# A change to a kernel

A Trainium2 kernel in Tile. Each change is traced through the code before it is run; then its result is given, and at the end why.

## The inputs

From the reference program:

~~~python
D_MODEL = 1024
BATCH = 1
SEQ = 512
DEPTH = 2
DEC_BATCH = 8
DEC_SEQ = 8
PAST_LEN = 256
PAGE_SIZE = 128
BRANCH_WIDTH = D_MODEL // 2
N_BRANCH = 3
S5_WIDTH = BRANCH_WIDTH
S5_GROUP = 16
S5_GROUPS = S5_WIDTH // S5_GROUP
S5_STATE = 64
FOX_HEAD_DIM = 64
FOX_HEADS = BRANCH_WIDTH // FOX_HEAD_DIM
FOX_WIDTH = FOX_HEADS * FOX_HEAD_DIM
Q_BLOCK = 128
SSD_WIDTH = BRANCH_WIDTH
SSD_HEAD_DIM = 64
SSD_HEADS = SSD_WIDTH // SSD_HEAD_DIM
SSD_GROUPS = 2
SSD_STATE = 128
SSD_CONV = 4
SSD_CHUNK = 128
SSD_CONV_DIM = SSD_WIDTH + 2 * SSD_GROUPS * SSD_STATE
D_IN = N_BRANCH * D_MODEL + S5_WIDTH + 3 * FOX_WIDTH + FOX_HEADS + SSD_WIDTH + SSD_CONV_DIM + SSD_HEADS
D_FF = ((8 * D_MODEL // 3 + 127) // 128) * 128
N_EXPERTS = 8
TOP_K = 2
D_FF_EXPERT = D_MODEL
N_DENSE = (DEPTH + 1) // 2
N_MOE = DEPTH // 2
ALPHA = (2 * DEPTH) ** 0.25
BETA = (8 * DEPTH) ** -0.25
LN_EPS = 1e-5
RMS_EPS = 1e-5
kernel_name = 'hybrid_s5_fox_ssd_decoder_step'
~~~

The reference program's inputs, by name, type and shape:

~~~text
x_prompt: float32 [1, 512, 1024]
x_sample: float32 [8, 8, 1024]
cache_k: float32 [2, 20, 128, 8, 64]
cache_v: float32 [2, 20, 128, 8, 64]
cache_logf: float32 [2, 20, 128, 8]
page_table: int32 [8, 2]
state_s5_re: float32 [2, 8, 32, 64]
state_s5_im: float32 [2, 8, 32, 64]
state_conv: float32 [2, 8, 3, 1024]
state_ssd: float32 [2, 8, 8, 64, 128]
w_in: float32 [2, 1024, 6672]
b_gate: float32 [2, 3, 1024]
b_fgate: float32 [2, 8]
s5_lam_re: float32 [2, 32, 64]
s5_lam_im: float32 [2, 32, 64]
s5_log_dt: float32 [2, 32]
s5_b_re: float32 [2, 32, 64, 16]
s5_b_im: float32 [2, 32, 64, 16]
s5_c_re: float32 [2, 32, 16, 64]
s5_c_im: float32 [2, 32, 16, 64]
s5_d: float32 [2, 512]
s5_w_glu: float32 [2, 512, 512]
s5_b_glu: float32 [2, 512]
ssd_conv_w: float32 [2, 4, 1024]
ssd_conv_b: float32 [2, 1024]
ssd_dt_bias: float32 [2, 8]
ssd_a_log: float32 [2, 8]
ssd_d: float32 [2, 8]
ssd_norm_w: float32 [2, 512]
w_branch_s5: float32 [2, 512, 1024]
w_branch_fox: float32 [2, 512, 1024]
w_branch_ssd: float32 [2, 512, 1024]
w_o: float32 [2, 1024, 1024]
ln1_g: float32 [2, 1024]
ln1_b: float32 [2, 1024]
ln2_g: float32 [2, 1024]
ln2_b: float32 [2, 1024]
ffn_w_gate: float32 [1, 1024, 2816]
ffn_w_up: float32 [1, 1024, 2816]
ffn_w_down: float32 [1, 2816, 1024]
moe_w_router: float32 [1, 1024, 8]
moe_b_router: float32 [1, 8]
moe_w_gate: float32 [1, 8, 1024, 1024]
moe_w_up: float32 [1, 8, 1024, 1024]
moe_w_down: float32 [1, 8, 1024, 1024]
~~~

## The kernel

This version passes the check below. Parts that the changes do not touch are left out, as marked.

~~~python
import math
from contextlib import ExitStack, nullcontext
import concourse.bass as bass
import concourse.tile as tile
from concourse import mybir
from concourse._compat import with_exitstack
F32 = mybir.dt.float32
F32R = mybir.dt.float32r
I32 = mybir.dt.int32
U32 = mybir.dt.uint32
AF = mybir.ActivationFunctionType
OP = mybir.AluOpType
AX = mybir.AxisListType
ET = mybir.EngineType
PSUM = bass.MemoryType.PSUM
DRAM = bass.MemoryType.DRAM
P = 128
D = 1024
NP_ = 512
NB, NS = 8, 8
T = NP_ + NB * NS
HF = T // 2
KT = D // P
# ... lines 24 to 26 left out
C_GATE, C_U, C_Q, C_K, C_V, C_FG, C_Z, C_XBC, C_DT = 0, 3072, 3584, 4096, 4608, 5120, 5128, 5640, 6664
DFF = 2816
NE, FE = 8, 1024
CAP = 176
# ... lines 31 to 43 stand in the diff
    act, dve, pool, pe, sp = nc.scalar, nc.vector, nc.gpsimd, nc.tensor, nc.sync
    consts = ctx.enter_context(tc.tile_pool(name="consts", bufs=1))
    wk = ctx.enter_context(tc.tile_pool(name="wk", bufs=2))
    ps = ctx.enter_context(tc.tile_pool(name="ps", bufs=1, space=PSUM))
    dr = ctx.enter_context(tc.tile_pool(name="dr", bufs=1, space=DRAM))
    xx = ctx.enter_context(ExitStack())
# ... lines 50 to 56 stand in the diff
        return U("A", shape, dt, name)
    def SW(name="s"):
        return U("S", [P, 512], F32, name)
    def phase(name, **bufs):
        st_ = ExitStack()
        cur["pool"] = st_.enter_context(tc.tile_pool(name=name, bufs=1, reuse_waits="tile"))
        cur["bufs"] = bufs
        return st_
    def W5(name="w"):
        return U("W", [P, 512], F32, name)
    def V5(name="v"):
        return wk.tile([P, 512], F32, name=name, tag="v5", bufs=4)
    def MM(n=HF, name="mm"):
        return ps.tile([P, 512], F32, name=name, tag="mm", bufs=2)
    def PX(name="px"):
        return ps.tile([P, 512], F32, name=name, tag="px", bufs=2)
    def PA(name="pa"):
        return ps.tile([P, 512], F32, name=name, tag="pa", bufs=1)
    def PF(name="pf"):
        return ps.tile([P, 512], F32, name=name, tag="pf", bufs=2)
    def P5(name="p5"):
        return ps.tile([P, 512], F32, name=name, tag="p5", bufs=1)
    def cp(out, in_):
        return act.activation(out, in_, AF.Copy)
    def mul(e, out, a, b):
        return e.tensor_tensor(out, a, b, op=OP.mult)
# ... lines 83 to 86 left out
    def stt(out, a, s, b, op0, op1):
        dve.scalar_tensor_tensor(out, a, s, b, op0=op0, op1=op1)
# ... lines 89 to 96 left out
    def bc(ap, axis, n):
        u = ap.unsqueeze(axis)
        shp = list(u.shape)
        shp[axis] = n
        return u.to_broadcast(shp)
    def dexp(out, x, n):
        ki_ = wk.tile([P, 80], I32, name="eki", bufs=1)
        f = wk.tile([P, 3, 80], F32, name="ef", bufs=1)
# ... lines 105 to 133 left out
    pidx = consts.tile([P, 1], I32, name="pidx")
    pool.iota(pidx, pattern=[[0, 1]], base=0, channel_multiplier=1)
    pb_i = consts.tile([P, 1], I32, name="pb_i")
    dve.tensor_scalar(pb_i, pidx, 3, None, op0=OP.arith_shift_right)
# ... lines 138 to 182 left out
    dve.tensor_scalar(me_i, pidx, 4, 1, op0=OP.arith_shift_right, op1=OP.bitwise_and)
# ... lines 184 to 193 left out
    sp.dma_start(out=pgt, in_=pt_flat.unsqueeze(0).to_broadcast([P, 16]))
    pgi = []
# ... lines 196 to 198 left out
        dve.tensor_tensor(t, t, pidx.to_broadcast([P, 16]), op=OP.add)
# ... lines 200 to 209 left out
        sp.dma_start(out=xt[:n], in_=src)
    def x_tr(i):
        n = P if i < 4 else 64
        xt = xts[i]
        for k0 in (0, 4):
            pt = (PX, PF)[k0 // 4]("xp")
            pv = pt.rearrange("p (k t) -> p k t", k=4)
            for k in range(4):
                tr(pv[:, k, :n], xt[:n, (k0 + k) * P:(k0 + k + 1) * P], n)
            s = slice(i * P, i * P + n)
            split(xh[:, k0:k0 + 4, s], xl[:, k0:k0 + 4, s], pv[:, :, :n])
# ... lines 221 to 223 left out
    def wload(src, c0, ncol, kt, after=None):
# ... lines 225 to 231 left out
        if after is not None:
            tc.add_manual_dep(i_.ins, after.ins.name, mybir.DependencyInfo(
                mybir.DependencyClass.Sync, mybir.DependencyReason.DATA), reason="gather first")
        return raw
    def wsplit(raw, ncol, kt, e=None):
        w = []
        for a in range(0, kt, 4):
            n = min(4, kt - a)
# ... lines 240 to 245 left out
            if e is None:
# ... lines 247 to 250 left out
            w.append((hi, lo))
        return w
    def mm3(outs, w, kt, x, sls, st=True, sp_=True, m=P):
        for o, s in zip(outs, sls):
            for k in range(kt):
                wh_, wl_ = w[k // 4]
# ... lines 257 to 263 stand in the diff
        for hs in (((0,), (1,)) if by_half else ((0, 1),)):
            for j in range(ncol // P):
                w = wsplit(first.pop(0) if first else wload(src, c0 + j * P, P, kt), P, kt)
                o = [MM()[:, :HF] for h in hs]
                mm3(o, w, kt, x, [HS[h] for h in hs])
# ... lines 269 to 271 left out
    KZ = [dr.tile([4, P, 256], F32, name=f"KZ{l}") for l in range(2)]
    KD = [dr.tile([4, P, 2, 512], F32, name=f"KD{l}") for l in range(2)]
    QD = [dr.tile([4, P, 2, 512], F32, name=f"QD{l}") for l in range(2)]
    VD = [dr.tile([4, P, 512], F32, name=f"VD{l}") for l in range(2)]
    XD = [dr.tile([8, P, T], F32, name=f"XD{l}") for l in range(2)]
    FD = [dr.tile([4, P, T], F32, name=f"FD{l}") for l in range(2)]
    YS = [dr.tile([4, P, T], F32, name=f"YS{l}") for l in range(2)]
    MD = [dr.tile([8, P, T], F32, name=f"MD{l}") for l in range(2)]
    GD = [dr.tile([24, P, T], F32, name=f"GD{l}") for l in range(2)]
    ZD = [dr.tile([4, P, T], F32, name=f"ZD{l}") for l in range(2)]
    CD = [dr.tile([P, 2, 16, 144], F32, name=f"CD{l}") for l in range(2)]
    BD = [dr.tile([P, 16, 2, P], F32, name=f"BD{l}") for l in range(2)]
    UD = [dr.tile([512, 576], F32, name=f"UD{l}") for l in range(2)]
    YD = [dr.tile([512, 576], F32, name=f"YD{l}") for l in range(2)]
    CTD = [dr.tile([8, 512], F32, name=f"CTD{l}") for l in range(2)]
    a8 = [consts.tile([P, 2, 8, 16], F32, name=f"a8{l}") for l in range(2)]
    def cmul(e, orr, oi, ar, ai, br_, bi, t):
        mul(e, orr, ar, br_)
        mul(e, t, ai, bi)
        sub(e, orr, orr, t)
# ... lines 292 to 298 stand in the diff
        for i, nm in enumerate(("s5_lam_re", "s5_lam_im")):
            sp.dma_start(out=lam[:, i, :].rearrange("p (a n) -> p a n", a=2),
                         in_=A[nm][l].rearrange("(a g) n -> g a n", a=2))
        ldt = wk.tile([P, 16], F32, name="ldt", bufs=1)
        for a in range(2):
            sp.dma_start(out=ldt[a * 64:(a + 1) * 64],
                         in_=A["s5_log_dt"][l, a * 16:(a + 1) * 16].unsqueeze(0).to_broadcast([64, 16]))
        dq = wk.tile([P, 4], F32, name="dq", bufs=1)
        dl = lamt[:4, 256:384]
# ... lines 308 to 320 stand in the diff
        bb = s5b[:, 0:512].rearrange("p (i g c) -> p i g c", i=2, g=16)
        cc = s5b[:, 512:1024].rearrange("p (i g c) -> p i g c", i=2, g=16)
        lr, li, dt, th, mag, kf, r, rc, wv, sn, cs, ar, ai, nr, den, qr, qi, t1 = [sm[:, i] for i in range(18)]
# ... lines 324 to 330 left out
        ki = wk.tile([P, 16], I32, name="ki", bufs=1)
# ... lines 332 to 337 left out
        stt(r, kf, -c1, th, OP.mult, OP.add)
        stt(r, kf, -c2, r, OP.mult, OP.add)
        stt(r, kf, -c3, r, OP.mult, OP.add)
        lim = 3.1415925
        for src, off, dst in ((r, 0.0, sn), (r, math.pi / 2, cs)):
# ... lines 343 to 367 left out
        def powers(t, i1):
            tmp = wk.tile([P, 4, 16], F32, name="ptmp", bufs=1)
            for s, n in ((1, 1), (2, 2), (4, 4)):
                o = i1 + s
                m = lambda q: bc(t[:, q, i1 + s - 1, :], 1, n)
                v = lambda q: t[:, q, i1:i1 + n, :]
                cmul(e, t[:, 0, o:o + n, :], t[:, 1, o:o + n, :], m(0), m(1), v(0), v(1), tmp[:, :n])
# ... lines 375 to 390 stand in the diff
        cp(s5b[:, 512:1024], pt)
        bbd = []
        for i in range(2):
            t_ = V5("bbd").rearrange("p (g a c) -> p g a c", g=16, a=2)
            pool.memset(t_, 0.0)
# ... lines 396 to 408 stand in the diff
            mul(en, o0, cr, pr_)
            mul(en, t_, ci, pi_)
            sub(en, o0, o0, t_)
            mul(en, o1, cr, pi_)
            mul(en, t_, ci, pr_)
            stt(o1, o1, -1.0, t_, OP.mult, OP.subtract)
# ... lines 415 to 421 stand in the diff
                    tr(pt[:, g * P:(g + 1) * P], bm[:, i, g].rearrange("p s c -> p (s c)"), P)
                cp(bo[:, :, i, :], pt.rearrange("p (g c) -> p g c", g=4))
            pool.dma_start(out=BD[l][:, gs], in_=bo)
            pt = P5()
            for g in range(4):
                for i in range(2):
                    pe.matmul(pt[g * 32:(g + 1) * 32, 0:P], lhsT=bbd[i][:, q * 4 + g].rearrange("p a c -> p (a c)"),
                              rhs=ca[:, i, g, 0:8].rearrange("p t c -> p (t c)"), start=(i == 0), stop=(i == 1))
            kz = wk.tile([P, HF], F32, name="kz", tag="v288", bufs=4)
            pool.memset(kz[:, 0:P], 0.0)
# ... lines 432 to 437 stand in the diff
            for s in range(8):
                act.dma_start(out=uc[a][s * 16:(s + 1) * 16],
                              in_=UD[l].rearrange("(g c) (s k) -> s c g k", c=16, s=8)[7 - s, :, a * 16:(a + 1) * 16])
        V = [UA([P, 16, 73], name=f"V{i}") for i in range(2)]
        s5s = V5("s5s")
        s5f = V5("s5f")
        vs = [s5s[:, i * P:(i + 1) * P].rearrange("p (g b) -> p g b", g=16) for i in range(2)]
        h0 = [s5s[:, (2 + i) * P:(3 + i) * P] for i in range(2)]
        for i, nm in enumerate(("state_s5_re", "state_s5_im")):
            sh = wk.tile([P, HF], F32, name="sh", tag="v288", bufs=4)[:, 0:P]
            for a in range(2):
                act.dma_start(out=sh[:, a * 64:(a + 1) * 64],
                              in_=A[nm][l].rearrange("b (a g) n -> a b g n", a=2)[a])
# ... lines 451 to 455 left out
        for q in range(4):
            bm = UA([P, 4, 2, P], name="bmu")
            act.dma_start(out=bm, in_=BD[l][:, q * 4:q * 4 + 4])
            for i in range(2):
                pt = P5()
                pv = pt[:, :288].rearrange("p (g k) -> p g k", g=4)
# ... lines 462 to 495 left out
        for b in range(1, 8):
            C = [bc(V[i][:, :, 8 + b * 8], 2, 7) for i in range(2)]
# ... lines 498 to 531 left out
        for q in range(4):
# ... lines 533 to 540 left out
            for a in range(2):
                tu = tus[:, a:8:2]
                pt = P5()
                pv = pt[:, :288].rearrange("p (g k) -> p g k", g=4)
# ... lines 545 to 548 left out
                yv = yg[a][:, q * 4:q * 4 + 4, :]
# ... lines 550 to 598 left out
    def load_params(l):
        params_dma(l)
        params_tr(l)
    def params_dma(l):
        prow[l] = rows = V5("prow")[:104, 0:P]
        for nm, r0, n in (("b_gate", R_BG, 24), ("ln1_g", R_L1G, 8), ("ln1_b", R_L1B, 8), ("ln2_g", R_L2G, 8),
                          ("ln2_b", R_L2B, 8), ("ssd_conv_w", R_CW, 32), ("ssd_conv_b", R_CB, 8),
                          ("s5_b_glu", R_GLU, 4), ("ssd_norm_w", R_NW, 4)):
            s = A[nm][l]
            if len(s.shape) == 2:
                s = s.rearrange("a b -> (a b)")
            sp.dma_start(out=rows[r0:r0 + n], in_=s.rearrange("(r c) -> r c", c=P))
        for i, nm in enumerate(("b_fgate", "ssd_dt_bias", "ssd_a_log", "ssd_d")):
            sp.dma_start(out=tokp[l][:, i * 8:(i + 1) * 8], in_=A[nm][l].unsqueeze(0).to_broadcast([P, 8]))
    def params_tr(l):
        rows = prow[l]
        pt = PX()
        tr(pt[:, :104], rows, 104)
        cp(prm[l], pt[:, :104])
        dve.tensor_scalar(prm[l][:, R_BG:R_BG + 24], prm[l][:, R_BG:R_BG + 24], 0.5, None, op0=OP.mult)
        dve.tensor_scalar(prm[l][:, R_CW:R_CB + 8], prm[l][:, R_CW:R_CB + 8], 0.5, None, op0=OP.mult)
        dve.tensor_scalar(prm[l][:, R_NW:R_NW + 4], prm[l][:, R_NW:R_NW + 4], 0.5, None, op0=OP.mult)
# ... lines 621 to 627 stand in the diff
            if h == 0:
                us[j] = wk.tile([P, 8, 72], F32, name="us", tag="xp", bufs=4)
            ov = o.rearrange("p (k s) -> p s k", s=8)
            for a, b, k0 in (((0, 36, 8),), ((0, 28, 44), (28, 36, 0)))[h]:
                cp(us[j][:, :, k0:k0 + b - a], ov[:, :, a:b])
            if h == 1:
                i_ = pool.dma_start(out=UD[l][j * P:(j + 1) * P].rearrange("p (s k) -> p s k", s=8), in_=us[j])
                if j == 0:
                    S["late"] = i_
            for at, f in hooks:
                if (j, h) == at:
                    f()
        colblocks(A["w_in"][l], C_U, 512, 8, X, ev_u, by_half=True, first=first)
    def mixer(l):
        w_in = A["w_in"][l]
        raw = wload_fd(w_in)
        w = wsplit(raw, 16, 8)
        fd = wk.tile([16, T], F32, name="fd", tag="xp", bufs=4)
        o = [MM()[:16, :HF] for h in range(2)]
        mm3(o, w, 8, X, HS, m=16)
        for h in range(2):
            cp(fd[:, HS[h]], o[h])
        pt = PX()
        pv = pt[:, :80].rearrange("p (i c) -> p i c", c=16)
# ... lines 652 to 675 left out
        stt(ss[:, 2], ss[:, 2], 2.0, ss[:, 0], OP.mult, OP.mult)
        lf1 = lf.rearrange("p i a h -> p (i a h)")
        stt(lf1, lf1, 0.0, ss[:, 2], OP.max, OP.add)
# ... lines 679 to 681 left out
        S["lf"] = lf
        cs8 = wk.tile([P, 8, 24], F32, name="cs8", bufs=1)
        pt = PX()
        for j0 in (0, 4):
            cst = W5("cst")
            act.dma_start(out=cst[:24], in_=A["state_conv"][l].rearrange("b j c -> (b j) c")[:, j0 * P:j0 * P + 512])
            for j in range(4):
                tr(pt[:, (j0 + j) * 24:(j0 + j + 1) * 24], cst[:24, j * P:(j + 1) * P], 24)
        cp(cs8.rearrange("p a b -> p (a b)"), pt[:, :192])
# ... lines 691 to 700 stand in the diff
        fillers(l)
        y5 = s5_glu(l, *sg)
        yv = hilo(y5)
        fill_z(l, 4 - NZ[l], NZ[l])
        merge5(l, yv)
    def dense(src, c0, kt, x, hs=(0, 1)):
        w = wsplit(wload(src, c0, P, kt), P, kt)
        o = [MM()[:, :HF] for h in hs]
        mm3(o, w, kt, x, [HS[h] for h in hs])
        return o
    def kqv_fox(l, w_in):
        kS, qS = S["kS"], S["qS"] = [wk.tile([P, 4, 64], F32, name=n, bufs=1) for n in ("kS", "qS")]
        vn = S["vn"] = wk.tile([P, 512], F32, name="vn", bufs=1)
        pool.memset(vn[64:], 0.0)
        vS = wk.tile([P, HF], F32, name="vS", tag="h288", bufs=4)[:, 0:256].rearrange("p (j t) -> p j t", j=4)
        def tok(v, out, D_):
# ... lines 717 to 719 left out
            d = wk.tile([P, T], F32, name="tok", tag="xp", bufs=4)[:, 0:512]
# ... lines 721 to 724 left out
        def kqv(j):
            cs = slice(j * P, (j + 1) * P)
            ov = lambda oi: O[oi][l, 0].rearrange("(i p) h d -> p i (h d)", p=P)[:, :, cs]
            ts = []
# ... lines 729 to 754 left out
        pt = PF()
# ... lines 756 to 759 left out
        pt = PF()
# ... lines 761 to 814 left out
        for hp in range(4):
# ... lines 816 to 824 left out
            for h2 in range(2):
                for i in range(4):
                    pend.append(((hp, i, h2), front(hp, i, h2)))
                    if len(pend) > FLAG:
                        u_, r_ = pend.pop(0)
                        back(*u_, r_)
        for u_, r_ in pend:
            back(*u_, r_)
    def lag(units, front, back, n):
        pend = []
        for u in units:
            pend.append((u, front(*u)))
            if len(pend) > n:
                u_, r_ = pend.pop(0)
# ... lines 839 to 854 stand in the diff
                if l == 0:
                    pool.tensor_copy(lmv[64:, :, k, e], bc(ident[64:, 64:128].rearrange("p (s e q) -> p s e q", s=4, e=2)[:, :, e], 2, 2))
                pool.tensor_tensor(lmv[:64, :, k, e], l4[:, 2 * k:2 * k + 2].unsqueeze(1).unsqueeze(3).to_broadcast([64, 4, 2, 8]),
                                   bc(mq.rearrange("p (s e q) -> p s e q", s=4, e=2)[:, :, e], 2, 2), op=OP.mult)
        yt = U("ST", [P, 512], name="yfs")[:, 0:256].rearrange("p (k b q) -> p k b q", k=4, b=8)
        def front(bp):
# ... lines 861 to 865 left out
            for e in range(2):
                c0 = bp * 16 + e * 8
                dve.tensor_tensor(qbv[:, e, :, e], bc(qS[:, :, c0:c0 + 8], 2, 2),
                                  hm2.unsqueeze(1).unsqueeze(3).to_broadcast([P, 4, 2, 8]), op=OP.mult)
                for g in range(2):
                    dve.tensor_copy(lx[:, g, :, e],
                                    bc(lfp[:, bp * 4 + 2 * e + g].rearrange("p (k h) -> p k h", k=4), 3, 8))
            vpg = {}
            sc = PA()[:, :320]
# ... lines 875 to 956 left out
                xpt[j] = wk.tile([P, 603], F32, name="xp", tag="xp", bufs=4)
# ... lines 958 to 989 left out
    def ssd(l):
# ... lines 991 to 995 left out
        pt = PX()
# ... lines 997 to 1000 left out
        pt = PX()
# ... lines 1002 to 1014 left out
        def front(i):
            n = P if i < 4 else 64
            ts = slice(i * P, i * P + n)
# ... lines 1018 to 1056 left out
        def back(i, r_):
            XC, xdd, bt, yt = r_
            n = P if i < 4 else 64
            ts = slice(i * P, i * P + n)
# ... lines 1061 to 1133 left out
    def ssd_sample(l, adt, XC, xdd, bt, yo, h0s):
        adx = SW("adx")
        pool.tensor_copy(adx[:64].rearrange("p (h d) -> p h d", h=8), bc(adt[:64, 4, :], 2, 64))
        pt = PX()
# ... lines 1138 to 1142 left out
        for g in range(2):
# ... lines 1144 to 1154 left out
            for q in range(2):
# ... lines 1156 to 1167 left out
                for bh in range(2):
# ... lines 1169 to 1171 left out
                    mul(dve, hv, hv, bc(eto[:, hp, bh * 4:bh * 4 + 4], 2, P))
                    add(dve, hv, hv, pt.rearrange("p (b n) -> p b n", b=4))
                act.dma_start(out=hdst[hp], in_=t_)
    def wload_fd(w_in):
        raw = wt_([P, 8, P], F32, "wr")
# ... lines 1177 to 1188 stand in the diff
    def fill_z(l, j0, n):
        def ev_z(j, h, o):
            j += j0
            t_ = wk.tile([P, HF], F32, name="zt_", tag="h288", bufs=4)
            act.activation(t_, o, AF.Tanh, scale=0.5)
            stt(t_, t_, 1.0, o, OP.add, OP.mult)
            act.dma_start(out=ZD[l][j, :, HS[h]], in_=t_)
        if n:
# ... lines 1197 to 1239 stand in the diff
        for j in range(4):
            t = wk.tile([P, T], F32, name="yft", tag="xp", bufs=4)
            pool.dma_start(out=t, in_=FD[l][j])
            split(yh[j // 2][:, j % 2], yl[j // 2][:, j % 2], t)
        return YV(yh, yl)
    def hilo(y):
        yh = [UA([P, 2, T], F32R, name=f"yh{i}") for i in range(2)]
        yl = [UA([P, 2, T], F32R, name=f"yl{i}") for i in range(2)]
# ... lines 1248 to 1251 left out
    def xsum(h, j):
        t = U("XS", [P, HF], F32, name="xsum")
        add(dve if h else pool, t, xh[:, j, HS[h]].bitcast(F32), xl[:, j, HS[h]].bitcast(F32))
        return t
    def psum_(e, tiles, t):
        e.tensor_tensor(t, tiles[0], tiles[1], op=OP.add)
        for x in tiles[2:]:
            e.tensor_tensor(t, t, x, op=OP.add)
    class Norm:
# ... lines 1261 to 1267 left out
        def ready(self, j):
            R = self.R
# ... lines 1270 to 1277 left out
        def finish(self, pr, g0, b0, ecol, out, mid=None):
            R, h = self.R, self.h
# ... lines 1280 to 1288 left out
            pv = PX()
# ... lines 1290 to 1339 left out
    def ffn():
# ... lines 1341 to 1364 left out
        for c, (f0, f1) in enumerate(((0, 8), (8, 15), (15, NF))):
# ... lines 1366 to 1371 left out
            if r is None:
                r = [U("R", [P, 2, T], name=f"rf{i}") for i in range(4)]
            last = f1 == NF
            for hs in (((0,), (1,)) if last else ((0, 1),)):
                nrm = Norm(r, hs[0]) if last else None
                for j in range(8):
                    o = [MM()[:, :HF] for h in hs]
                    for a in range(f0, f1, 8):
                        b = min(a + 8, f1)
                        w = wsplit(wload(wd_[a * P:b * P], j * P, P, b - a), P, b - a)
                        mm3(o, w, b - a, (HV(0, a), HV(1, a)), [HS[h] for h in hs], st=(a == f0), sp_=(b == f1))
                    for h, o_ in zip(hs, o):
                        r_ = r[j // 2][:, j % 2, HS[h]]
                        if c == 0:
                            stt(r_, xsum(h, j), ALPHA, o_, OP.mult, OP.add)
                        else:
                            add(dve, r_, r_, o_)
                    if last:
                        nrm.ready(j)
# ... lines 1391 to 1397 stand in the diff
        mhl = [V2([U("M", [P, 2, T], F32R, name=f"m{q}{i}") for i in range(4)]) for q in "hl"]
        merge(l, yf, ys, mhl)
        mixer_out(l, mhl, out, done)
    with phase("mix0", **MA):
        for i in range(3):
            x_dma(i)
        uw = [wload(A["w_in"][0], C_U + j * P, P, 8) for j in range(2)]
        for i in (3, 4):
# ... lines 1406 to 1423 stand in the diff
    M = {}
    def route_init():
        M["wr"] = U("RW", [P, 8, 8], F32, name="rtw")
        pool.dma_start(out=M["wr"], in_=A["moe_w_router"][0].rearrange("(k p) e -> p k e", p=P))
# ... lines 1428 to 1435 stand in the diff
        M["sw"] = consts.tile([P, 2, 8], F32, name="rsw")
        M["io"] = io = U("W", [P, CAP], F32, name="io")
        pool.iota(io.bitcast(I32), pattern=[[1, CAP]], base=0, channel_multiplier=0)
        pool.tensor_copy(io, io.bitcast(I32))
        M["tl7"] = consts.tile([P, 2], F32, name="tl7")
    def route_prep():
        wb = U("RW", [P, 8, 8], F32, name="rtb")
        mul(dve, wb, M["wr"], bc(prm[1][:, R_L1B:R_L1B + 8], 2, 8))
        mul(dve, M["wr"], M["wr"], bc(prm[1][:, R_L1G:R_L1G + 8], 2, 8))
        pt = PX()
# ... lines 1446 to 1448 left out
    def route_mid(h, o, rs):
        if not h:
            M["lg"] = wk.tile([P, T], F32, name="lg", tag="xp", bufs=4)
        mul(dve, M["lg"][:8, HS[h]], o, rs[:8])
# ... lines 1453 to 1467 left out
    def route():
        sc = U("C", [P, 640], name="rsc")
        pt = PX()
        L = sc[:, 0:40].rearrange("p (a b) -> p a b", a=5)
# ... lines 1472 to 1482 left out
        ef = sc[:, 120:130].rearrange("p (a b) -> p a b", a=2)
# ... lines 1484 to 1494 left out
        pt = PX()
# ... lines 1496 to 1499 left out
        rp = sc[:, 378:388].rearrange("p (a b) -> p a b", a=2)
# ... lines 1501 to 1509 left out
        pl = PX()
        n_ = 0
        for c in range(2):
            for i in range(5):
                s_ = wk.tile([P, CAP], F32R, name="rsel", tag="h288", bufs=4)
                (dve, dve)[i % 2].tensor_scalar(s_, io, rp[:, c, i:i + 1], None, op0=OP.is_equal)
                pe.matmul(pl[:8, 0:CAP], lhsT=oht[:, c, i], rhs=s_, start=(n_ == 0), stop=(n_ == 9))
                n_ += 1
        ps_ = sc[:8, 440:440 + CAP]
        dve.tensor_copy(ps_, pl[:8, 0:CAP])
        pl = PX()
        for q in range(2):
            tr(pl[:CH_, q * 8:q * 8 + 8], ps_[:, q * CH_:(q + 1) * CH_], 8)
        tl = M["tl"]
        dve.tensor_scalar(tl[:CH_].rearrange("p q e -> p (q e)"), pl[:CH_, 0:16], -1.0, 0.0, op0=OP.add, op1=OP.max)
        M["tlx"] = dve.tensor_copy(M["tl7"][:CH_], pl[:CH_, 7:16:8])
        mc = sc[:, 425:426]
        dve.tensor_reduce(mc, pt[:, 64:72], axis=AX.X, op=OP.max)
        last_ = dve.tensor_copy(M["mci"][:, 0:1], mc)
        with tc.issue_after(last_.ins):
            dve.tensor_copy(M["mci"][:, 1:], pt[:, 64:72])
# ... lines 1531 to 1540 stand in the diff
            dexp(de, de, 5)
# ... lines 1542 to 1559 stand in the diff
            pool.indirect_dma_start(out=M["sw"][:CH_, q, e:e + 1], out_offset=None, in_=WT,
                                    in_offset=bass.IndirectOffsetOnAxis(ap=M["tw"][:CH_, q, e:e + 1], axis=0))
    def gather(tl0, tl1, tag="G"):
        g0, g1 = U(tag, [P, D], name="g0"), U(tag, [P, D], name="g1")
        pool.indirect_dma_start(out=g0[:CH_], out_offset=None, in_=X1D,
                                in_offset=bass.IndirectOffsetOnAxis(ap=tl0, axis=0))
        M["g1"] = pool.indirect_dma_start(out=g1[:CH_], out_offset=None, in_=X1D,
                                          in_offset=bass.IndirectOffsetOnAxis(ap=tl1, axis=0))
        return g0, g1
    def tokens(g):
        xe = U("XE", [P, 8, 2, CAP], F32R, name="xe")
        g0, g1 = g
        for k in range(0, 8, 2):
            pt = PX()
            pv = pt[:, :2 * CAP].rearrange("p (k t) -> p k t", k=2)
            for q in range(2):
                for i, g_ in enumerate((g0, g1)):
                    tr(pv[:, q, i * CH_:(i + 1) * CH_], g_[:CH_, (k + q) * P:(k + q + 1) * P], CH_)
            M["xs", k] = split(xe[:, k:k + 2, 0], xe[:, k:k + 2, 1], pv)
        return xe
    def expert(e, xe, dst, hook=None, pre=(), hold=(), last=None, defer=False, sw=None):
# ... lines 1581 to 1591 left out
            t = wk.tile([P, CAP], F32, name=name, tag="h288", bufs=4)
# ... lines 1593 to 1596 left out
        for f in range(8):
# ... lines 1598 to 1607 left out
            u_ = both(ou, "eu")
# ... lines 1609 to 1613 left out
        def back(j, y_):
# ... lines 1615 to 1623 left out
            if dst:
                dve.tensor_scalar(y1[:CH_, js], pt[:CH_, P:2 * P], sw[:CH_, 1], None, op0=OP.mult)
            else:
                act.activation(y1[:CH_, js], pt[:CH_, P:2 * P], AF.Copy, scale=sw[:CH_, 1])
                for q, y in enumerate((y0, y1)):
                    stt(yl[q][:CH_, js], pt[:CH_, q * P:(q + 1) * P], sw[:CH_, q], y[:CH_, js].bitcast(F32),
                        OP.mult, OP.subtract)
        def front(j):
            w = wsplit(wload(wd_, j * P, P, 8), P, 8)
            o = (MM, PF)[j % 2]()[:, :2 * CAP]
            mm2(o, w, he)
            if hook:
                hook(j, (y0, y1), None if dst else yl)
# ... lines 1637 to 1640 left out
            if j:
                back(j - 1, p_)
        def finish():
# ... lines 1644 to 1650 stand in the diff
        return (y0, y1), yl if not dst else None
    def overflow():
        cnt = nc.values_load(M["mci"][0:1, 0:1], min_val=0, max_val=T)
        with tc.If(cnt > CAP):
            dve.memset(M["warm"][:, 0:1], 1.0)
            z = U("CX", [P, D], name="tlz")[:, 0:NE * LT // P].bitcast(I32)
            dve.memset(z, 0)
            pool.dma_start(out=TL.rearrange("(p c) o -> p (c o)", p=P), in_=z)
            for c in range(2):
                for i in range(5):
                    n = P if i < 4 else 64
                    off = bass.IndirectOffsetOnAxis(ap=M["rows"][:n, 0, c, i:i + 1], axis=0)
                    pool.indirect_dma_start(out=TL, out_offset=off, in_=tokid[:n, i:i + 1], in_offset=None)
            z = U("CX", [P, D], name="yoz")
            pool.memset(z, 0.0)
            for i in range(0, NE * NOV * CAP, P):
                (sp, act)[i // P % 2].dma_start(out=YO[i:i + P], in_=z)
            with tc.For_i(0, NE) as e:
                for c in range(NOV):
                    ne = nc.values_load(M["mci"][0:1, bass.ds(e + 1, 1)], min_val=0, max_val=T)
                    with tc.If(ne > (c + 1) * CAP):
                        ti = wk.tile([P, 2], I32, name="ti", bufs=1)
                        r0 = e * LT + (c + 1) * CAP
                        for q in range(2):
                            pool.dma_start(out=ti[:CH_, q:q + 1], in_=TL[bass.ds(r0 + q * CH_, CH_)])
                        expert(e, tokens(gather(ti[:CH_, 0:1], ti[:CH_, 1:2], "CX")),
                               (YO, e * (NOV * CAP) + c * CAP))
            for i in range(5):
                n = P if i < 4 else 64
                xt = U("CX", [P, D], name="cx")
                sp.dma_start(out=xt[:n], in_=X1D[i * P:i * P + n])
# ... lines 1682 to 1701 stand in the diff
        pool.tensor_copy(io, io.bitcast(I32))
        for q in range(2):
            dve.tensor_scalar(sl[:CH_, q], io[:CH_], M["tl7"][:CH_, q:q + 1], None, op0=OP.is_equal)
        M["sl"] = sl
    CH = (slice(0, 512), slice(512, 768), slice(768, 1024))
    def csum(i, c, yy):
        n = P if i < 4 else 64
        xt = M["cx", i]
        pt = (PF if c == 0 or i % 2 else MM)()[:n, 0:CH[c].stop - CH[c].start]
        for q in range(2):
            for v in yy:
                pe.matmul(pt, lhsT=M["sl"][:CH_, q, i * P:i * P + n], rhs=v[q][:CH_, CH[c]],
                          start=(q == 0 and v is yy[0]), stop=(q == 1 and v is yy[1]))
        if c == 0:
            M["cbs", i] = wk.tile([P, 4, 6], F32, name="cbs", bufs=5)
        add(dve, xt[:n, CH[c]], pt, xt[:n, CH[c]])
        for u in range(CH[c].start, CH[c].stop, 256):
            dve.bn_stats(M["cbs", i][:n, u // 256], xt[:n, u:u + 256])
# ... lines 1720 to 1727 left out
    def combine(yy):
# ... lines 1729 to 1731 left out
        for i in range(5):
            n = P if i < 4 else 64
            xt = M["cx", i]
# ... lines 1735 to 1756 left out
    with phase("moe", XE=2, HE=2, G=4, YT=2, CX=5):
# ... lines 1758 to 1763 left out
        with tc.issue_after(M["pl"].ins), tc.issue_after(M["x1"].ins), tc.issue_after(M["tlx"].ins):
            pre = [(lambda w: lambda: w)(wsplit(x, P, 8, pool if i < NPP else None)) for i, x in enumerate(pre[:NPS])] + \
# ... lines 1766 to 1772 left out
        def wsplit2(x):
            with tc.issue_after(M["xs", 2].ins):
                return wsplit(x, P, 8)
        xe_ = {}
        def ahead(e):
            def hook(j, y, yl):
                if j == 1 and e < NE - 1:
                    slot_weights(e + 1)
                if e == NE - 1:
                    combine_part(j, y, yl)
                elif j == 4:
# ... lines 1784 to 1799 stand in the diff
        combine(yy)
_INS = ['x_prompt', 'x_sample', 'cache_k', 'cache_v', 'cache_logf', 'page_table', 'state_s5_re', 'state_s5_im',
        'state_conv', 'state_ssd', 'w_in', 'b_gate', 'b_fgate', 's5_lam_re', 's5_lam_im', 's5_log_dt', 's5_b_re',
        's5_b_im', 's5_c_re', 's5_c_im', 's5_d', 's5_w_glu', 's5_b_glu', 'ssd_conv_w', 'ssd_conv_b', 'ssd_dt_bias',
# ... lines 1804 to 1809 left out
def kernel(**inputs):
# ... lines 1811 to 1816 left out
    arrays, ins = {}, {}
    for name in _INS:
        a = _np.ascontiguousarray(inputs[name])
        arrays[f"in_{name}_dram"] = a
        ins[name] = nc.dram_tensor(f"in_{name}_dram", a.shape, _mybir.dt.from_np(a.dtype), kind="ExternalInput").ap()
# ... lines 1822 to 1826 left out
~~~

## The check

Each version is built for the chip and then run in the instruction-level simulator with its race detector on. The run must end, and the outputs must be finite and agree with the reference within bounds. A version can fail by a data race, a semaphore race, a deadlock, NaN or inf, wrong values, a read of memory that it has not written, or a refusal by the build. The simulator fills memory that was never written with NaN and refuses most reads of bytes that still belong to an earlier tile. Tile gives a tile its slot at its first write; tiles of one tag take their slots in the order in which the code first writes them, while other ready work may be reordered; a deadlock over slots is found when the kernel is built.

## Change 1, to the kernel above

~~~diff
--- before.py
+++ after.py
@@ -31,13 +31,13 @@
 CH_ = CAP // 2
 NOV = -(-(576 - CAP) // CAP)
 LT = (NOV + 1) * CAP
-ZR = (NE - 1) * CAP
 FLAG, SLAG, ZLAG = 3, 1, 1
 CD_ = 768
 NPRE, NPS, NPP = 5, 2, 1
 LAGE = 1
 NZ = (1, 1)
-SPILL = ((0,), (0,))
+SPILL = ((0, 1), (0,))
+GLEAD = 3
 @with_exitstack
 def decoder_step(ctx, tc, A, O):
     nc = tc.nc
@@ -50,7 +50,7 @@
     xp_ = xx.enter_context(tc.tile_pool(name="xx", bufs=1))
     wp = xx.enter_context(tc.tile_pool(name="wp", bufs=2))
     ctx.enter_context(tc.manual_schedule(engines={ET.SP}))
-    cur = {}
+    cur, S = {}, {}
     def U(tag, shape, dt=F32, name="u"):
         return cur["pool"].tile(shape, dt, name=name, tag=tag, bufs=cur["bufs"][tag])
     def UA(shape, dt=F32, name="u"):
@@ -257,7 +257,7 @@
                 a = k % 4
                 pe.matmul(o, lhsT=wh_[:, a, :m], rhs=x[0][:, k, s], start=(st and k == 0), stop=False)
                 pe.matmul(o, lhsT=wh_[:, a, :m], rhs=x[1][:, k, s], start=False, stop=False)
-                pe.matmul(o, lhsT=wl_[:, a, :m], rhs=x[0][:, k, s], start=False, stop=(sp_ and k == kt - 1))
+                S["mm"] = pe.matmul(o, lhsT=wl_[:, a, :m], rhs=x[0][:, k, s], start=False, stop=(sp_ and k == kt - 1))
     HS = (slice(0, HF), slice(HF, T))
     def colblocks(src, c0, ncol, kt, x, evac, by_half=False, first=()):
         first = list(first)
@@ -292,7 +292,7 @@
         mul(e, oi, ar, bi)
         mul(e, t, ai, br_)
         add(e, oi, oi, t)
-    def s5_prep(l):
+    def s5_steps(l):
         e = dve
         lamt = V5("lam")
         lam = lamt[:16, 0:256].rearrange("p (i n) -> p i n", i=2)
@@ -308,13 +308,27 @@
         dv = A["s5_d"][l].rearrange("(a q g c) -> a q g c", a=2, q=4, g=4)
         for a in range(2):
             sp.dma_start(out=dl.rearrange("p (g a c) -> p g a c", g=4, a=2)[:, :, a], in_=dv[a])
+        bl = V5("bl").rearrange("p (i g c) -> p i g c", i=2, c=16)
+        for i, nm in enumerate(("s5_b_re", "s5_b_im")):
+            for a in range(2):
+                sp.dma_start(out=bl[a * 64:(a + 1) * 64, i], in_=A[nm][l, a * 16:(a + 1) * 16].rearrange("g n c -> n g c"))
+        cl = V5("cl").rearrange("p (i g c) -> p i g c", i=2, g=2)
+        for i, nm in enumerate(("s5_c_re", "s5_c_im")):
+            for a in range(2):
+                sp.dma_start(out=cl[:, i, :, a * 64:(a + 1) * 64],
+                             in_=A[nm][l, a * 16:(a + 1) * 16].rearrange("(h g) c n -> (g c) h n", h=2))
+        yield
         pt = P5()
         for i in range(2):
             tr(pt[:, i * 16:(i + 1) * 16], lam[:, i, :], 16)
         tr(pt[:, 32:36], dl, 4)
         s5a = UA([P, 1152], name="s5a")
         s5b = UA([P, 1152], name="s5b")
-        s5t = U("R" if l else "A", [P, 1152], name="s5t")
+        if l:
+            s5t = U("R", [P, 1152], name="s5t")
+            s5u = s5t[:, 576:1088]
+        else:
+            s5t, s5u = U("T", [P, 8, P], name="s5t").rearrange("p a b -> p (a b)"), V5("s5u")
         sm = s5a[:, 0:384].rearrange("p (a g) -> p a g", g=16)
         pw = s5a[:, 384:672].rearrange("p (i t g) -> p i t g", i=2, t=9)
         t256 = s5t[:, 0:256].rearrange("p (g c) -> p g c", g=16)
@@ -375,16 +389,7 @@
         powers(pw, 1)
         e.tensor_copy(a8[l][:, :, 0, :], pw[:, :, 8, :])
         powers(a8[l], 0)
-        bl = V5("bl").rearrange("p (i g c) -> p i g c", i=2, c=16)
-        for i, nm in enumerate(("s5_b_re", "s5_b_im")):
-            for a in range(2):
-                sp.dma_start(out=bl[a * 64:(a + 1) * 64, i], in_=A[nm][l, a * 16:(a + 1) * 16].rearrange("g n c -> n g c"))
         cmul(e, bb[:, 0], bb[:, 1], bc(qr, 2, 16), bc(qi, 2, 16), bl[:, 0], bl[:, 1], t256)
-        cl = V5("cl").rearrange("p (i g c) -> p i g c", i=2, g=2)
-        for i, nm in enumerate(("s5_c_re", "s5_c_im")):
-            for a in range(2):
-                sp.dma_start(out=cl[:, i, :, a * 64:(a + 1) * 64],
-                             in_=A[nm][l, a * 16:(a + 1) * 16].rearrange("(h g) c n -> (g c) h n", h=2))
         pt = P5()
         for i in range(4):
             tr(pt[:, i * P:(i + 1) * P], cl[:, i // 2, i % 2, :], P)
@@ -396,13 +401,15 @@
             for a in range(2):
                 pool.tensor_copy(t_[a * 64:(a + 1) * 64, :, a], bb[a * 64:(a + 1) * 64, i])
             bbd.append(t_)
-        for q in range(4):
+        yield
+        cb = {}
+        def tables(q):
             gs = slice(q * 4, q * 4 + 4)
             ca = UA([P, 2, 4, 9, 16], name="ca")
             bm = UA([P, 2, 4, 8, 16], name="bm")
             en = dve
             t_ = s5t[:, 0:576].rearrange("p (g t c) -> p g t c", g=4, t=9)
-            t2_ = s5t[:, 576:1088].rearrange("p (g t c) -> p g t c", g=4, t=8)
+            t2_ = s5u.rearrange("p (g t c) -> p g t c", g=4, t=8)
             cr, ci = bc(cc[:, 0, gs], 2, 9), bc(cc[:, 1, gs], 2, 9)
             pr_, pi_ = [bc(pw[:, i, :, gs].rearrange("p t g -> p g t"), 3, 16) for i in range(2)]
             o0, o1 = ca[:, 0], ca[:, 1]
@@ -415,7 +422,11 @@
             cmul(dve if l else pool, bm[:, 0], bm[:, 1], pr_[:, :, 0:8], pi_[:, :, 0:8],
                  bc(bb[:, 0, gs], 2, 8), bc(bb[:, 1, gs], 2, 8), t2_)
             pool.dma_start(out=CD[l][:, :, gs, :], in_=ca.rearrange("p i g t c -> p i g (t c)"))
-            bo = UA([P, 4, 2, P], name="bo")
+            cb[q] = ca, bm
+        def products(q):
+            gs = slice(q * 4, q * 4 + 4)
+            ca, bm = cb.pop(q)
+            bo = UA([P, 4, 2, P], name="bo") if l else U("T", [P, 8, P], name="bo").rearrange("p (g i) s -> p g i s", g=4)
             for i in range(2):
                 pt = P5()
                 for g in range(4):
@@ -432,6 +443,16 @@
             cp(kz[:, P + 16:2 * P], pt[:, 16:P])
             stt(kz[:, P:P + 16], id16, dq[:, q:q + 1], pt[:, 0:16], OP.mult, OP.add)
             pool.dma_start(out=KZ[l][q], in_=kz[:, 0:256])
+        for q in range(4):
+            tables(q)
+            yield
+            if q:
+                products(q - 1)
+                yield
+        products(3)
+    def s5_prep(l):
+        for _ in s5_steps(l):
+            pass
     def s5_scan_and_out(l):
         uc = [UA([P, 16, 72], name=f"uc{i}") for i in range(2)]
         for a in range(2):
@@ -621,7 +642,6 @@
         dve.tensor_scalar(bglu[l], prm[l][:, R_GLU:R_GLU + 4], 0.5, None, op0=OP.mult)
         dexp(tokp[l][:, 16:24], tokp[l][:, 16:24], 8)
         dve.tensor_scalar(tokp[l][:, 16:24], tokp[l][:, 16:24], -1.0, None, op0=OP.mult)
-    S = dict(nc=nc)
     def u_proj(l, hooks=(), first=()):
         us = {}
         def ev_u(j, h, o):
@@ -691,10 +711,13 @@
         S["cs8"] = cs8
         if l:
             u_proj(l)
+        else:
+            for j in range(8):
+                gate_out(l, 0, j)
+                with tc.issue_after(S["mm"].ins):
+                    next(s5g, None)
         conv(l, w_in)
         ssd(l)
-        if l == 0:
-            s5_prep(0)
         kqv_fox(l, w_in)
         sg = s5_scan_and_out(l)
         fox_sample(l)
@@ -839,16 +862,20 @@
                 back(*u_, r_)
         for u_, r_ in pend:
             back(*u_, r_)
+    lfps = {}
+    def gather_logs(l):
+        lfps[l] = lfp = wk.tile([P, 16, 8], F32, name="lfp", bufs=2)
+        clf = A["cache_logf"].rearrange("l n p h -> (l n p) h")
+        for i in range(16):
+            pool.indirect_dma_start(out=lfp[:, i, :], out_offset=None, in_=clf,
+                                    in_offset=bass.IndirectOffsetOnAxis(ap=pgi[l][:, i:i + 1], axis=0))
     def fox_sample(l):
         kS, qS, vn = S["kS"], S["qS"], S["vn"]
         lf = S["lf"]
-        lfp = wk.tile([P, 16, 8], F32, name="lfp", bufs=1)
-        clf = A["cache_logf"].rearrange("l n p h -> (l n p) h")
+        lfp = lfps[l]
         ck = A["cache_k"].rearrange("l n p h d -> (l n p) (h d)")
         cv = A["cache_v"].rearrange("l n p h d -> (l n p) (h d)")
         off = lambda i: bass.IndirectOffsetOnAxis(ap=pgi[l][:, i:i + 1], axis=0)
-        for i in range(16):
-            pool.indirect_dma_start(out=lfp[:, i, :], out_offset=None, in_=clf, in_offset=off(i))
         l4 = lf[:64, 4, 0, :]
         for k in range(4):
             for e in range(2):
@@ -1177,12 +1204,17 @@
         for i, c in enumerate((C_FG, C_DT)):
             sp.dma_start(out=raw[:, :, i * 8:(i + 1) * 8], in_=w_in[:, c:c + 8].rearrange("(k p) c -> p k c", p=P))
         return raw
-    def gate(l, br_, j, tag=None):
+    def gtile(tags=None):
+        if tags:
+            return [U(q, [P, HF], F32, name="gt") for q in tags]
+        t = wk.tile([P, T], F32, name="gt", tag="xp", bufs=4)
+        return [t[:, HS[h]] for h in range(2)] + [t]
+    def gate_out(l, br_, j):
+        act.dma_start(out=GD[l][br_ * 8 + j], in_=gate(l, br_, j)[2])
+    def gate(l, br_, j, tags=None):
         o = dense(A["w_in"][l], br_ * 1024 + j * P, 8, X)
-        t = []
+        t = gtile(tags)
         for h in range(2):
-            t.append(U(tag, [P, HF], F32, name="gt") if tag else
-                     wk.tile([P, HF], F32, name="gt", tag="h288", bufs=4))
             c0 = R_BG + br_ * 8 + j
             act.activation(t[h], o[h], AF.Tanh, scale=0.5, bias=prm[l][:, c0:c0 + 1])
         return t
@@ -1197,43 +1229,49 @@
             colblocks(A["w_in"][l], C_Z + j0 * P, n * P, 8, X, ev_z)
     def fillers(l):
         for br_ in SPILL[l]:
-            for j in range(8):
-                for h, t in enumerate(gate(l, br_, j)):
-                    act.dma_start(out=GD[l][br_ * 8 + j, :, HS[h]], in_=t)
+            for j in range(8 if l or br_ else 0):
+                gate_out(l, br_, j)
         fill_z(l, 0, 4 - NZ[l])
-    def gated(l, br_, j, yv):
+    def gated(l, br_, j, yv, t):
         wb = A[("w_branch_s5", "w_branch_fox", "w_branch_ssd")[br_]][l]
-        tag = "GT" if br_ else None
-        if br_ in SPILL[l]:
-            t = []
-            for h in range(2):
-                t.append(U(tag, [P, HF], F32, name="gt") if tag else
-                         wk.tile([P, HF], F32, name="gt", tag="h288", bufs=4))
-                pool.dma_start(out=t[h], in_=GD[l][br_ * 8 + j, :, HS[h]])
-        else:
-            t = gate(l, br_, j, tag)
         o = dense(wb, j * P, 4, yv)
         for h in range(2):
             stt(t[h], t[h], 1.0, o[h], OP.add, OP.mult)
         return t
     def merge5(l, yv):
         for j in range(8):
-            t = gated(l, 0, j, yv)
-            for h in range(2):
-                act.dma_start(out=MD[l][j, :, HS[h]], in_=t[h])
+            t = gtile()
+            pool.dma_start(out=t[2], in_=GD[l][j])
+            act.dma_start(out=MD[l][j], in_=gated(l, 0, j, yv, t)[2])
     def merge(l, yf, ys, mhl):
+        seq = [(2, j) for j in range(8)] if 1 in SPILL[l] else \
+            [(1, 0), (1, 1), (1, 2)] + [x for j in range(5) for x in ((1, j + 3), (2, j))] + [(2, 5), (2, 6), (2, 7)]
+        ready = {}
+        def gates(n):
+            while seq and len(ready) < n:
+                u = seq.pop(0)
+                ready[u] = gate(l, *u, ("GT", "GT"))
         def front(j):
             m5 = wk.tile([P, T], F32, name="m5", tag="xp", bufs=4)
             pool.dma_start(out=m5, in_=MD[l][j])
-            t = gated(l, 1, j, yf)
+            if 1 in SPILL[l]:
+                t = gtile(("XS", "SQ"))
+                for h in range(2):
+                    pool.dma_start(out=t[h], in_=GD[l][8 + j, :, HS[h]])
+            else:
+                gates(GLEAD)
+                t = ready.pop((1, j))
+            t = gated(l, 1, j, yf, t)
             for h in range(2):
                 add(dve, m5[:, HS[h]], m5[:, HS[h]], t[h])
             return m5
         def back(j, m5):
-            t = gated(l, 2, j, ys)
+            gates(GLEAD)
+            t = gated(l, 2, j, ys, ready.pop((2, j)))
             for h in range(2):
                 add(dve, m5[:, HS[h]], m5[:, HS[h]], t[h])
                 split(mhl[0][:, j, HS[h]], mhl[1][:, j, HS[h]], m5[:, HS[h]])
+        gates(GLEAD)
         lag([(j,) for j in range(8)], front, back, 3)
     def load_yf(l):
         yh, yl = [[U("C", [P, 2, T], F32R, name=f"yf{q}{i}") for i in range(2)] for q in "hl"]
@@ -1391,7 +1429,7 @@
                 if last:
                     nrm.finish(prm[0], R_L2G, R_L2B, 0, to_x)
     MA = dict(A=7, K=1, Q=1, V=1, S=5, SR=7, ST=2, T=3, W=4, CB=2, YO=3)
-    MB = dict(C=8, M=8, W=2, L=2, RW=2, XS=3, SQ=3, GT=4)
+    MB = dict(C=8, M=8, W=2, L=2, RW=2, XS=3, SQ=3, GT=6)
     def mixer_end(l, out, done=None):
         yf = load_yf(l)
         ys = gate_z(l, A["w_in"][l])
@@ -1406,18 +1444,20 @@
             x_dma(i)
         for i in range(3):
             x_tr(i)
-        u_proj(0, (((0, 0), lambda: x_tr(3)), ((1, 0), lambda: x_tr(4)), ((2, 0), lambda: params_dma(0)),
-                   ((0, 1), lambda: params_tr(0))), uw)
+        gather_logs(0)
+        s5g = s5_steps(0)
+        u_proj(0, (((0, 0), lambda: x_tr(3)), ((1, 0), lambda: x_tr(4)), ((1, 0), lambda: params_dma(0)),
+                   ((2, 0), lambda: next(s5g)), ((0, 1), lambda: params_tr(0)), ((1, 1), lambda: next(s5g))), uw)
         mixer(0)
     with phase("mix0b", **MB):
         mixer_end(0, to_x)
     with phase("ffn", A=5, H=10, R=4, L=2, XS=2, SQ=3):
         load_params(1)
         s5_prep(1)
+        gather_logs(1)
         ffn()
     X1D = dr.tile([T, D], F32, name="X1D")
-    X1C = dr.tile([T, D], F32, name="X1C")
-    YB = dr.tile([ZR + 1, D], F32, name="YB")
+    X1C = dr.tile([T + CAP, D], F32, name="X1C")
     WT = dr.tile([T * NE, 1], F32, name="WT")
     YO = dr.tile([NE * NOV * CAP, D], F32, name="YO")
     TL = dr.tile([NE * LT, 1], I32, name="TL")
@@ -1428,8 +1468,12 @@
         brt = consts.tile([P, 8], F32, name="brt")
         pool.dma_start(out=brt, in_=A["moe_b_router"][0].unsqueeze(0).to_broadcast([P, 8]))
         M["brt"] = brt
-        M["rows"] = consts.tile([P, 3, 2, 5], I32, name="rrow")
-        M["wts"] = consts.tile([P, 4, 2, 5], F32, name="rwt")
+        M["rows"] = consts.tile([P, 2, 2, 5], I32, name="rrow")
+        M["wts"] = consts.tile([P, 2, 2, 5], F32, name="rwt")
+        M["ts"] = consts.tile([P, 2, 8], I32, name="rts")
+        M["sl1"] = consts.tile([P, 2], F32, name="rsl1")
+        for q in range(2):
+            dve.tensor_scalar(M["sl1"][:, q:q + 1], pidx, T + 1.0 + q * CH_, None, op0=OP.add)
         M["tl"] = consts.tile([P, 2, 8], I32, name="rtl")
         M["mci"] = consts.tile([P, 1 + NE], I32, name="rmci")
         M["tw"] = consts.tile([P, 2, 8], I32, name="rtw8")
@@ -1531,10 +1575,14 @@
             rows, wts = M["rows"], M["wts"]
             tq = sc[:, 400:410].rearrange("p (a b) -> p a b", a=2)
             stt(rows[:, 0], ef, float(LT), rp, OP.mult, OP.add)
-            dve.tensor_scalar(wts[:, 1], rp, float(CAP), None, op0=OP.is_lt)
-            dve.tensor_scalar(wts[:, 2], rp, float(CAP), None, op0=OP.is_ge)
+            dve.tensor_scalar(wts[:, 1], rp, float(CAP), None, op0=OP.is_ge)
             dve.tensor_scalar(tq, rp, float(-CAP), 0.0, op0=OP.add, op1=OP.max)
-            stt(rows[:, 2], ef, float(NOV * CAP), tq, OP.mult, OP.add)
+            stt(rows[:, 1], ef, float(NOV * CAP), tq, OP.mult, OP.add)
+            v_ = pl[:CH_, 0:16]
+            u_ = sc[:CH_, 440:456]
+            stt(u_.rearrange("p (q e) -> p q e", q=2), v_.rearrange("p (q e) -> p q e", q=2), 0.0, bc(M["sl1"][:CH_], 2, 8),
+                OP.is_equal, OP.mult)
+            stt(M["ts"][:CH_].rearrange("p q e -> p (q e)"), v_, -1.0, u_, OP.add, OP.add)
             wt = wts[:, 0]
             de = sc[:, 410:415]
             sub(dve, de, mx[:, :, 1], mx[:, :, 0])
@@ -1542,18 +1590,13 @@
             dve.tensor_scalar(wt[:, 0], de, 1.0, ALPHA, op0=OP.add, op1=OP.mult)
             dve.reciprocal(wt[:, 0], wt[:, 0])
             mul(dve, wt[:, 1], de, wt[:, 0])
-            mul(dve, wts[:, 2], wts[:, 2], wt)
+            mul(dve, wts[:, 1], wts[:, 1], wt)
             for c in range(2):
                 mul(dve, tmp[:, c], oh[:, c], bc(wt[:, c], 2, 8))
             add(dve, tmp[:, 0], tmp[:, 0], tmp[:, 1])
             wtv = WT.rearrange("(t e) o -> t (e o)", e=8)
             act.dma_start(out=wtv[0:512].rearrange("(i p) e -> p i e", p=P), in_=tmp[:, 0, 0:4])
             act.dma_start(out=wtv[512:T], in_=tmp[:64, 0, 4])
-            dve.tensor_scalar(wts[:, 3], ef, NE - 1.0, None, op0=OP.is_lt)
-            mul(dve, wts[:, 1], wts[:, 1], wts[:, 3])
-            stt(tq, ef, float(CAP), rp, OP.mult, OP.add)
-            stt(tq, tq, float(-ZR), wts[:, 1], OP.add, OP.mult)
-            dve.tensor_scalar(rows[:, 1], tq, float(ZR), None, op0=OP.add)
             stt(M["tw"][:CH_], tl[:CH_], 8.0, bc(e8f[:CH_], 1, 2), OP.mult, OP.add)
     def slot_weights(e):
         for q in range(2):
@@ -1644,7 +1687,11 @@
             back(7, r_)
             if dst:
                 for q, y in enumerate((y0, y1)):
-                    act.dma_start(out=dst[0][bass.ds(dst[1] + q * CH_, CH_)], in_=y[:CH_])
+                    if sw is None:
+                        act.dma_start(out=dst[0][bass.ds(dst[1] + q * CH_, CH_)], in_=y[:CH_])
+                    else:
+                        pool.indirect_dma_start(out=X1C, in_=y[:CH_], in_offset=None, compute_op=OP.add,
+                                                out_offset=bass.IndirectOffsetOnAxis(ap=M["ts"][:CH_, q, e:e + 1], axis=0))
         if defer:
             return finish
         finish()
@@ -1682,20 +1729,14 @@
                 for c in range(2):
                     gt = U("CX", [P, D], name="cg")
                     pool.indirect_dma_start(out=gt[:n], out_offset=None, in_=YO,
-                                            in_offset=bass.IndirectOffsetOnAxis(ap=M["rows"][:n, 2, c, i:i + 1], axis=0))
-                    stt(xt[:n], gt[:n], M["wts"][:n, 2, c, i:i + 1], xt[:n], OP.mult, OP.add)
+                                            in_offset=bass.IndirectOffsetOnAxis(ap=M["rows"][:n, 1, c, i:i + 1], axis=0))
+                    stt(xt[:n], gt[:n], M["wts"][:n, 1, c, i:i + 1], xt[:n], OP.mult, OP.add)
                 sp.dma_start(out=X1C[i * P:i * P + n], in_=xt[:n])
     def combine_start():
-        rows = M["rows"]
         for i in range(5):
             n = P if i < 4 else 64
             M["cx", i] = xt = U("CX", [P, D], name="cx")
-            sp.dma_start(out=xt[:n], in_=X1C[i * P:i * P + n])
-        for c in range(2):
-            for i in range(5):
-                n = P if i < 4 else 64
-                pool.indirect_dma_start(out=M["cx", i][:n], out_offset=None, in_=YB, compute_op=OP.add,
-                                        in_offset=bass.IndirectOffsetOnAxis(ap=rows[:n, 1, c, i:i + 1], axis=0))
+            pool.dma_start(out=xt[:n], in_=X1C[i * P:i * P + n])
         sl = U("HE", [P, 2, T], F32R, name="sl")
         io = wk.tile([P, T], F32, name="io", tag="xp", bufs=4)
         pool.iota(io.bitcast(I32), pattern=[[1, T]], base=1, channel_multiplier=0)
@@ -1784,16 +1825,13 @@
                     xe_[e + 1] = tokens(nxt)
             return hook
         fin = None
-        z = U("CX", [P, D], name="zr")
-        pool.memset(z[:1], 0.0)
-        pool.dma_start(out=YB[ZR:ZR + 1], in_=z[:1])
         for e in range(NE):
             xe = xe_[e] if e else tokens(nxt)
             if e == 0:
                 slot_weights(0)
             if e < NE - 1:
                 nxt = gather(*tls(e + 1))
-            fin = expert(e, xe, (YB, e * CAP) if e < NE - 1 else None, ahead(e),
+            fin = expert(e, xe, True if e < NE - 1 else None, ahead(e),
                          pre if e == 0 else (), hold if e == 0 else (),
                          fin if e < NE - 1 else (lambda f=fin: (f(), combine_start())), e < NE - 1, M["sw"][:, :, e:e + 1])
         yy = fin
~~~

### Trace

1. The diff, in order.
- Constants: `ZR` goes, `SPILL[0]` becomes (0, 1), `GLEAD = 3` arrives.
- `S` is created beside `cur`; `mm3` stores its last matmul in `S["mm"]`.
- `s5_prep` becomes the generator `s5_steps`: loads of `bl` and `cl` move up, `s5t` moves to tag T and `s5u` to v5 for layer 0, and the q loop splits into `tables(q)` and `products(q)` (tag A, PSUM p5).
- `mixer(0)` interleaves `gate_out` with `next(s5g, None)`; the old call after `ssd` goes.
- `gather_logs` takes the 16 gathers of `lfp`, now with bufs=2.
- Gates: `gtile`, `gate_out`, `gated`, `merge5`, `merge` (tags xp, XS, SQ, GT; DRAM GD and MD); GT goes from 4 to 6.
- MoE: `YB` goes, `X1C` has T + CAP rows, `ts` and `sl1` arrive, `rows` and `wts` shrink; experts 0 to 6 accumulate into `X1C` by indirect DMA.

2. Generator count in layer 0. The hooks at (2,0) and (1,1) make two `next` calls, reaching the first and second `yield`. The rest is t0, t1, p0, t2, p1, t3, p2, p3: seven yields and the end. `for j in range(8)` makes eight calls, and the default `None` absorbs the end. Every table and product is emitted before `conv`.

3. Tag v5, four slots, layer 0. First writes run `prow`, `lam`, `bl`, `cl`: four slots. Does `bbd` find one? `params_tr` at (0,1) reads `prow` before the call at (1,1), and `lam`, `bl` and `cl` end with the transposes and the `cmul`. Then `bbd[0]`, `bbd[1]` and `s5u` are live, three of four. The SP queue is manual, but its loads at (2,0) need only the slots beside that of `prow`. This fits.

4. Tag T in layer 0, three slots: `s5t` is held through t3, and one `bo` at a time uses another slot. `s5t` is now 1024 wide; `t_` uses 0:576, and `t2_` moved to `s5u` of exactly 4·8·16 = 512. Any further uses of `s5t` in the omitted lines cannot be checked.

5. Tag A in layer 0, `MA = dict(A=7, ...)`. Trips:
- t0: `s5a`, `s5b`, `ca0`, `bm0` make 4.
- t1: `ca1`, `bm1` make 6.
- p0: `bo` comes from T; `ca0` and `bm0` end.
- t2: `ca2`, `bm2`: one slot was spare and the others are released by p0. The peak of 6 fits in 7.
- t3 and p3 repeat that pattern.

6. Tag A in layer 1. Does the same sequence fit the other phase? The call is `s5_prep(1)` inside `with phase("ffn", A=5, H=10, R=4, L=2, XS=2, SQ=3)`, and `UA` returns `U("A", ...)` with `bufs=cur["bufs"][tag]`, so five slots. `s5t` is `U("R", ...)` and takes none. In the old order one q needed `s5a`, `s5b`, `ca`, `bm`, `bo`, exactly five, and `ca`, `bm` and `bo` ended before the next q.
The new order is `tables(0)`, `tables(1)`, `products(0)`, since `if q:` skips the product at q = 0 and `for _ in s5_steps(l): pass` does not alter emission.
- `s5a`: slot 1, live because `pw = s5a[:, 384:672]` is read by every `tables(q)`.
- `s5b`: slot 2, live because `bb` and `cc` are read by every `tables(q)`.
- `ca0`, `bm0`: slots 3 and 4.
- `ca1`: slot 5.
- `bm1`: first written by `cmul(dve if l else pool, bm[:, 0], ...)`; no slot remains.

7. Can reordering release a slot for `bm1`? The candidates are `ca0`, `bm0` and `ca1`.
- `bm0` ends after both rounds of `tr(pt[...], bm[:, i, g]...)` in `products(0)`. Round i = 0 writes a `P5()` tile, and p5 has bufs=1. Round i = 1 needs that bank back, which needs `cp(bo[:, :, i, :], pt...)`. For l = 1, `bo = UA([P, 4, 2, P])` is also tag A, and its first write comes after that of `bm1`. Hence `bm1` waits for `bm0`, `bm0` for round 1, round 1 for the copy into `bo`, and `bo` for a slot behind `bm1`.
- `ca0` is read by `rhs=ca[:, i, g, 0:8]`, whose output is a third `P5()` tile, first written behind both transpose rounds. It is stuck behind the same copy.
- `ca1` is read by `products(1)`, later still.
Even if `bo` were ranked before `bm1`, it would find all five slots occupied. The cycle is closed on every schedule that keeps first-write order per tag.

8. Could `s5a` or `s5b` be freed and renewed? Both are single tiles read by `tables(2)` and `tables(3)`, so their releases lie later. In a static Python unroll nothing else supplies a slot. The suspicion holds.

9. `merge`, layer 0: `seq` is (2,0) to (2,7); three gates ahead use 3·2 = 6 GT slots, equal to GT=6. `back(1)` adds (2,3) after `back(0)` consumed (2,0). `front` uses XS and SQ and consumes them at once. `m5` holds four xp slots at lag 3, and no gate takes xp there. It fits.

10. `merge`, layer 1: consumption is (1,0) to (1,3), (2,0), (1,4), (2,1), (1,5), (2,2), (1,6), (2,3), (1,7), (2,4) to (2,7). `seq` lists that same order, 3 + 10 + 3 = 16 units, so `ready.pop` never misses.

11. GD: layer 0 branch 0 is written by the mixer loop before `merge5` reads `GD[l][j]`; branch 1 is written by `fillers` at rows 8 to 15, which `front` reads as `GD[l][8 + j]`. Layer 1 writes branch 0 in `fillers`. Every row read has a writer.

12. MoE: an empty slot has v = 0, so `ts` = −1 + (T + 1 + q·88 + p) = 576 + 88q + p, at most 751, within the 752 rows of `X1C`. A filled slot gives v − 1. Indices within one DMA are distinct, as the Trainium skill's DMA page requires of an accumulating scatter. That DMA is issued from `pool`, where the same page puts accumulation. Whether rows 576 to 751 hold written bytes before the first accumulate is not settled by the printed lines, but it would be met only when the program runs.

13. Weighing. Steps 6 and 7 give a slot cycle on tag A in phase ffn: six tiles are needed, and seven with `bo`, against A=5. It is found while the kernel is built, ahead of any run-time question such as step 12. No printed operand is refused earlier, though any uses of `s5t` in the omitted lines remain unchecked. The forecast is a deadlock over slots, with `bm1` of layer 1 as the tile that never gets its place.

Verdict before the run: it deadlocks (chance of passing: 4 in 100).

### Result

The version deadlocked.

~~~text
DeadlockException: Deadlock detected!
Tile sh_17318 (needed by I-17319, InstDMACopy from kernel.py::470) is waiting for a slot of tag 'v288' of pool 'wk' (bufs=4); all of that tag's slots are held by kz_9197, kz_9240, kz_9283, kz_9311.
Tile p5_9181 (needed by I-9182, InstMatmult from kernel.py::204) is waiting for a slot of tag 'p5' (without tag= or offset=, a tile's tag is its name) of pool 'ps' (bufs=1); all of that tag's slots are held by p5_9175.
Tile bm_9160 (needed by I-9167, InstTensorTensor from kernel.py::82) is waiting for a slot of tag 'A' of pool 'ffn' (bufs=5); all of that tag's slots are held by bm_9145, ca_9144, ca_9159, s5a_9005, s5b_9006.
Tile xsum_10999 (needed by I-11000, InstTensorTensor from kernel.py::84) is waiting for a slot of tag 'XS' of pool 'ffn' (bufs=2); all of that tag's slots are held by xsum_10933, xsum_10936.
Tile rf3_10476 (needed by I-10935, InstTensorScalarPtr from kernel.py::88) is waiting for a slot of tag 'R' of pool 'ffn' (bufs=4); all of that tag's slots are held by rf0_10473, rf1_10474, rf2_10475, s5t_9007.
Tile mm_10939 (needed by I-10951, InstMatmult from kernel.py::258) is waiting for a slot of tag 'mm' (without tag= or offset=, a tile's tag is its name) of pool 'ps' (bufs=2); all of that tag's slots are held by mm_10873, mm_10874.
Tile wh_11067 (needed by I-11069, InstActivation from kernel.py::80) is waiting for a slot of tag 'wh' (without tag= or offset=, a tile's tag is its name) of pool 'wp' (bufs=4); all of that tag's slots are held by wh_10943, wh_10947, wh_11007, wh_11011.
Tile wr_11267 (needed by I-11268, InstDMACopy from kernel.py::231) is waiting for a slot of tag 'wr' (without tag= or offset=, a tile's tag is its name) of pool 'wp' (bufs=3); all of that tag's slots are held by wr_11065, wr_11136, wr_11196.
If the tiles on a line above must be live at the same time, raise bufs= for their tag or give some of them another tag.
[cut]
~~~

## Trying a fix

Steps 6 and 7 found it: `bm_9160` waits on tag A of `ffn` (bufs=5), held by `bm_9145`, `ca_9144`, `ca_9159`, `s5a_9005`, `s5b_9006`; `p5_9181` waits behind `p5_9175`. The message is cut. Layer 1 needs table and product together; more slots would cost unproven SBUF space.

~~~diff
--- before.py
+++ after.py
@@ -447,8 +447,9 @@
             tables(q)
             yield
-            if q:
-                products(q - 1)
+            if l or q:
+                products(q if l else q - 1)
                 yield
-        products(3)
+        if not l:
+            products(3)
     def s5_prep(l):
         for _ in s5_steps(l):
~~~

Layer 1 now holds `s5a`, `s5b`, one `ca`, one `bm` and `bo`: five of five, as before the change. Products 0 to 3 are each emitted once, and layer 0 keeps its lag and seven yields. No space is added. The main remaining risk is hidden: accumulates into `X1C` rows 576 to 751 without a printed initial write, or a slot or value fault later in the build. Chance of passing: 71 in 100.

The patched version passed the check.

The run confirms that emitting each product right after its table in layer 1 lets the build end and the check pass; the patched version was not run on a chip. The patch cures the fault for the check. It gives up the one-table lead in layer 1 and keeps it in layer 0. `A=7` in phase ffn would be another place to mend, with its SBUF space untested.

## Why change 1 failed

The deciding rule is that tiles of one tag are first written in the order of the code, so no reordering lets `bo` pass the second `ca` and the second `bm`. It comes from the check's description. Before the change, one loop body made `ca`, `bm` and `bo` beside `s5a` and `s5b`, and the last use of those three came before the next q asked for a slot.

On a chip. The build stops while the instructions are being ordered, so no program exists and nothing reaches a chip.

The trace in hindsight. The forecast before the run was right, by the real cause. Steps 6 and 7 decided it, and they hold.

Step 4 left any omitted uses of `s5t` open, and step 12 left open the unwritten rows 576 to 751 of `X1C`. The failing build settled neither. The patched version keeps the change's lines for both and passed, so the check objects to neither. Whether left-out lines write those rows first stays open on this page. The same pass bears out steps 3, 5 and 9 to 11, which closed other places.

To carry over. When a loop body is split so that one stage runs an iteration ahead, recount the live tiles per tag in every phase that calls it, with that phase's own bufs. Check also whether the consumer's output tile shares the tag with the tiles it would free.
